# A change to a kernel

A Trainium2 kernel in Tile for eight cores. Each change is traced through the code before it is run; then its result is given, and at the end why.

## The inputs

From the reference program:

~~~python
D_MODEL = 1024
BATCH = 1
SEQ = 256
DEPTH = 2
D_MIX = D_MODEL
CONV_DIM = D_MIX // 4
CONV_K = 3
MLA_HEADS = 8
MLA_NOPE = 64
MLA_ROPE = 32
MLA_V = 64
MLA_Q_RANK = 384
MLA_KV_RANK = 256
LRU_DIM = D_MIX // 4
LRU_BLOCKS = 4
LRU_BW = LRU_DIM // LRU_BLOCKS
LRU_CONV_K = 4
LRU_C = 8.0
ROPE_THETA = 10000.0
Q_BLOCK = 128
D_FF = 3584
N_EXPERTS = 8
TOP_K = 2
N_DENSE = (DEPTH + 1) // 2
N_MOE = DEPTH // 2
DN_ALPHA = (2.0 * DEPTH) ** 0.25
DN_BETA = (8.0 * DEPTH) ** -0.25
LN_EPS = 1e-5
RMS_EPS = 1e-6
IN_SPLITS = (CONV_DIM, CONV_DIM, CONV_DIM, MLA_Q_RANK, MLA_KV_RANK, MLA_ROPE, LRU_DIM, LRU_DIM)
D_IN = sum(IN_SPLITS)
MIX_SPLITS = (CONV_DIM, MLA_HEADS * MLA_V, LRU_DIM)
kernel_name = "hymba_style_conv_mla_rglru_moe_encoder"
~~~

The reference program's inputs, by name, type and shape, before any split over the cores:

~~~text
x: bfloat16 [1, 256, 1024]
ln_in_g: bfloat16 [1024]
ln_in_b: bfloat16 [1024]
w_in: bfloat16 [2, 1024, 1952]
conv_w: bfloat16 [2, 3, 256]
q_norm_g: bfloat16 [2, 384]
w_uq: bfloat16 [2, 384, 768]
kv_norm_g: bfloat16 [2, 256]
w_ukv: bfloat16 [2, 256, 1024]
lru_conv_w: bfloat16 [2, 4, 256]
lru_conv_b: bfloat16 [2, 256]
lru_wa: bfloat16 [2, 2, 4, 64, 64]
lru_ba: bfloat16 [2, 2, 256]
lru_wi: bfloat16 [2, 2, 4, 64, 64]
lru_bi: bfloat16 [2, 2, 256]
lru_lam: bfloat16 [2, 2, 256]
mix_norm_g: bfloat16 [2, 1024]
w_out: bfloat16 [2, 1024, 1024]
ln1_g: bfloat16 [2, 1024]
ln1_b: bfloat16 [2, 1024]
dense_w_gate: bfloat16 [1, 1024, 3584]
dense_w_up: bfloat16 [1, 1024, 3584]
dense_w_down: bfloat16 [1, 3584, 1024]
moe_w_router: bfloat16 [1, 1024, 8]
moe_w_gate: bfloat16 [1, 8, 1024, 3584]
moe_w_up: bfloat16 [1, 8, 1024, 3584]
moe_w_down: bfloat16 [1, 8, 3584, 1024]
ln2_g: bfloat16 [2, 1024]
ln2_b: bfloat16 [2, 1024]
~~~

## The kernel

This version passes the check below.

~~~python
import ml_dtypes
import numpy as np
from concourse import bass, mybir
F32 = mybir.dt.float32
F16 = mybir.dt.float16
BF16 = mybir.dt.bfloat16
I32 = mybir.dt.int32
ALU = mybir.AluOpType
AF = mybir.ActivationFunctionType
AX = mybir.AxisListType
GROUPS = [list(range(8))]
ALL8 = ("core_a", "core_b", "hbm")
ALPHA = float((2.0 * 2) ** 0.25)
SCALE = float(96 ** -0.5)
def input_shard_spec():
    return {
        "x": (None, ALL8, None),
        "conv_w": (None, None, ALL8),
        "w_uq": (None, None, ALL8),
        "w_ukv": (None, None, ALL8),
        "lru_wa": (None, None, ("core_a", "core_b"), None, "hbm"),
        "lru_wi": (None, None, ("core_a", "core_b"), None, "hbm"),
        "lru_ba": (None, None, ALL8),
        "lru_bi": (None, None, ALL8),
        "lru_lam": (None, None, ALL8),
        "dense_w_gate": (None, None, ALL8),
        "dense_w_up": (None, None, ALL8),
        "dense_w_down": (None, ALL8, None),
        "moe_w_gate": (None, ALL8, None, None),
        "moe_w_up": (None, ALL8, None, None),
        "moe_w_down": (None, ALL8, None, None),
    }
def _consts():
    c = np.zeros((128, 1280), np.float32)
    c[:, 0:128] = 1.0 / 1024
    c[:, 128:256] = 1.0
    g = c[:, 256:384]
    g[0:64, 0:64] = 1.0 / 512
    g[64:96, 64:96] = 1.0 / 256
    g[96:128, 96:128] = 1.0 / 256
    c[:, 384:512] = np.arange(128, dtype=np.float32)[None, :]
    c[:, 512:640] = (np.arange(128)[:, None] < np.arange(128)[None, :]).astype(np.float32)
    pos = np.arange(256, dtype=np.float32)
    inv = np.float32(10000.0) ** (-np.arange(0, 32, 2, dtype=np.float32) / np.float32(32))
    ang = (pos[:, None] * inv[None, :]).astype(np.float32)
    cos, sin = np.cos(ang).T, np.sin(ang).T
    cc, ss = np.concatenate([cos, cos], 0), np.concatenate([-sin, sin], 0)
    c[0:32, 640:896], c[32:64, 640:896] = cc, ss
    c[64:96, 640:896] = cc * np.float32(SCALE)
    c[64:96, 896:1152] = ss * np.float32(SCALE)
    c[:, 1152:1280] = (np.arange(128)[:, None] // 4 == np.arange(128)[None, :] // 4) / 1024.0
    h = np.eye(128).astype(np.float16)
    return c, h, np.eye(128).astype(ml_dtypes.bfloat16)
def kernel(tc, ins, outs):
    nc = tc.nc
    V, S, G, T, Q = nc.vector, nc.scalar, nc.gpsimd, nc.tensor, nc.sync
    out = outs[0]
    cnp, hnp, bnp = _consts()
    cdr = nc.inline_tensor(cnp, "k_const_f32")
    hdr = nc.inline_tensor(hnp, "k_const_f16")
    bdr = nc.inline_tensor(bnp, "k_const_bf16")
    pid = Q.partition_id()
    own32 = pid * 32
    oth32 = (pid // 2) * 64 + (32 - (pid % 2) * 32)
    def sync_dep(a, b):
        tc.add_manual_dep(
            a.ins, b.ins.name,
            mybir.DependencyInfo(mybir.DependencyClass.Sync, mybir.DependencyReason.DATA),
            reason="pacing",
        )
    from contextlib import ExitStack
    with ExitStack() as es:
        wp = es.enter_context(tc.sbuf_pool(name="wp", bufs=1))
        cp = es.enter_context(tc.sbuf_pool(name="cp", bufs=1))
        bk = es.enter_context(tc.sbuf_pool(name="bk", bufs=1))
        pp = es.enter_context(tc.psum_pool(name="pp", bufs=8))
        def ps(dt=F32, n=512):
            return pp.tile([128, n], dt, name="psb", tag="psb")
        mxs = ExitStack()
        wk = mxs.enter_context(tc.sbuf_pool(name="mx", bufs=1))
        def r128(ap):
            return ap.rearrange("(k c) -> k c", c=128)
        xin = cp.tile([32, 1024], BF16, name="xin")
        Q.dma_start(out=xin[:], in_=ins["x"][0])
        identb = cp.tile([128, 128], BF16, name="identb")
        Q.dma_start(out=identb[:], in_=bdr[:, :])
        cones = cp.tile([128, 128], F32, name="cones")
        S.dma_start(out=cones[:], in_=cdr[:, 0:128])
        pr0 = cp.tile([16, 128], BF16, name="pr0")
        S.dma_start(out=pr0[0:8, :], in_=r128(ins["ln_in_g"][:]))
        S.dma_start(out=pr0[8:16, :], in_=r128(ins["ln_in_b"][:]))
        identh = cp.tile([128, 128], F16, name="identh")
        cf = cp.tile([128, 512], F32, name="cf")
        rope = wk.tile([128, 512], F32, name="rope")
        ropeo = wk.tile([64, 32], F32, name="ropeo")
        pr = cp.tile([128, 128], BF16, name="pr")
        pr2 = cp.tile([48, 128], BF16, name="pr2")
        epsb = cp.tile([128, 3], F32, name="epsb")
        for i, v in enumerate((1e-5, 1e-6, 1e-18)):
            V.memset(epsb[:, i:i + 1], v)
        V.memset(pr[:], 0.0)
        V.memset(pr2[:], 0.0)
        state = {"gate": None}
        def gate(inst):
            state["gate"] = inst
        def ld(out_ap, in_ap, q=None):
            d = (q or Q).dma_start(out=out_ap, in_=in_ap)
            if state["gate"] is not None:
                sync_dep(d, state["gate"])
            return d
        W = [dict() for _ in range(2)]
        def load_lat(l):
            win = ins["w_in"][l].rearrange("(k p) c -> p k c", p=128)
            W[l]["lat"] = []
            for i in range(2):
                t = wp.tile([128, 4, 704], BF16, name="lat%d_%d" % (l, i), tag="D%d" % (3 + i))
                ld(t[:, :, 0:672], win[:, 4 * i:4 * i + 4, 768:1440], Q)
                G.tensor_copy(t[:, :, 672:688], t[:, :, 656:672])
                G.tensor_copy(t[:, :, 688:704], t[:, :, 640:656])
                W[l]["lat"].append(t)
        def load_mixer(l, mid=None):
            w = W[l]
            win = ins["w_in"][l].rearrange("(k p) c -> p k c", p=128)
            z = w["z"] = wk.tile([128, 8, 224], BF16, name="z%d" % l)
            for j, o in ((4, own32 + 1696), (6, oth32 + 1696), (0, own32), (1, own32 + 256), (2, own32 + 512), (3, own32 + 1440)):
                if j == 2 and mid:
                    mid()
                ld(z[:, :, 32 * j:32 * j + 32], win[:, :, bass.ds(o, 32)])
            uq_ = w["uq"] = wk.tile([128, 3, 128], BF16, name="uq%d" % l)
            ld(uq_[:, :, 0:96], ins["w_uq"][l].rearrange("(k p) c -> p k c", p=128))
            w["ukv"] = wk.tile([128, 2, 128], BF16, name="ukv%d" % l)
            ld(w["ukv"][:], ins["w_ukv"][l].rearrange("(k p) c -> p k c", p=128))
            hb = (pid % 2) * 32
            for nm in ("lru_wa", "lru_wi"):
                t = wk.tile([96, 2, 32], BF16, name=nm + str(l))
                w[nm] = t
                G.memset(t[:], 0.0)
                src = ins[nm][l, :, 0].rearrange("d r c -> r d c")
                ld(t[0:32], src[bass.ds(hb, 32)])
                ld(t[64:96], src[bass.ds(32 - hb, 32)])
            G.tensor_copy(z[:, :, 160:192], z[:, :, 128:160])
            G.tensor_copy(uq_[:, :, 96:112], uq_[:, :, 80:96])
            G.tensor_copy(uq_[:, :, 112:128], uq_[:, :, 64:80])
        def load_wout(l, halves=(0, 1), mid=None):
            wo = ins["w_out"][l]
            W[l].setdefault("out", [])
            for i in halves:
                t = wp.tile([128, 4, 1024], BF16, name="wout%d_%d" % (l, i), tag="D%d" % (5 + i))
                W[l]["out"].append(t)
                if i == 0 and mid:
                    mid(t)
                    continue
                ld(t[0:64], wo[256 + 256 * i:512 + 256 * i].rearrange("(r p) d -> p r d", p=64))
                ld(t[64:96], wo[128 * i:128 * i + 128].rearrange("(r p) d -> p r d", p=32))
                ld(t[96:128], wo[768 + 128 * i:896 + 128 * i].rearrange("(r p) d -> p r d", p=32))
        load_lat(0)
        for j, o in ((0, own32), (2, oth32)):
            lcw_ = ins["lru_conv_w"][:, :, :].rearrange("l k c -> (l k) c")
            Q.dma_start(out=pr2[0:8, 32 * j:32 * j + 32], in_=lcw_[:, bass.ds(o, 32)])
            Q.dma_start(out=pr2[8:10, 32 * j:32 * j + 32], in_=ins["lru_conv_b"][:, bass.ds(o, 32)])
        Q.dma_start(out=ropeo[:], in_=cdr[0:64, bass.ds(own32 + 640, 32)])
        for j, nm in enumerate(("lru_ba", "lru_bi", "lru_lam")):
            G.dma_start(out=pr2[10 + 2 * j:12 + 2 * j, 0:64], in_=ins[nm][:, :, :].rearrange("l d c -> l (d c)"))
        G.dma_start(out=pr2[16:22, 64:96], in_=ins["conv_w"][:, :, :].rearrange("l k c -> (l k) c"))
        G.dma_start(out=pr2[32:38, :], in_=ins["q_norm_g"][:, :].rearrange("l (k c) -> (l k) c", c=128))
        G.dma_start(out=pr2[38:42, :], in_=ins["kv_norm_g"][:, :].rearrange("l (k c) -> (l k) c", c=128))
        def late_params():
            for i, nm in enumerate(("ln1_g", "ln1_b", "ln2_g", "ln2_b")):
                ld(pr[16 + 16 * i:32 + 16 * i, :], ins[nm][:, :].rearrange("l (k c) -> (l k) c", c=128))
            for l in range(2):
                mg = ins["mix_norm_g"][l]
                rows = pr[90 + 8 * l:98 + 8 * l, :]
                ld(rows[:, 0:64], mg[256:768].rearrange("(r c) -> r c", c=64))
                ld(rows[:, 64:96], mg[0:256].rearrange("(r c) -> r c", c=32))
                ld(rows[:, 96:128], mg[768:1024].rearrange("(r c) -> r c", c=32))
        def transpose_params():
            pt_ps = ps(BF16, 1024)
            T.transpose(pt_ps[0:128, 0:128], pr[:], identb[:])
            V.tensor_copy(pt[:], pt_ps[:, 0:128])
        wr = cp.tile([128, 8, 8], BF16, name="wr")
        qmask = cp.tile([128, 128], F32, name="qmask")
        gq = cp.tile([128, 256], BF16, name="gq")
        bq = cp.tile([128, 256], BF16, name="bq")
        gsrc = ins["moe_w_gate"][0, 0].rearrange("(k p) c -> p k c", p=128)
        usrc = ins["moe_w_up"][0, 0].rearrange("(k p) c -> p k c", p=128)
        dsrc = ins["moe_w_down"][0, 0].rearrange("(j p) c -> p j c", p=128)
        dg = wp.tile([128, 8, 448], BF16, name="dg", tag="D0")
        du = wp.tile([128, 8, 448], BF16, name="du", tag="D1")
        dd = wp.tile([112, 4, 1024], BF16, name="dd", tag="D2")
        mg_t, mu_t = {}, {}
        def load_ff(which, j, pool=None):
            ts, src, nm = ((mg_t, gsrc, "mg"), (mu_t, usrc, "mu"))[which]
            t = (pool or wp).tile([128, 8, 512], BF16, name="%s%d" % (nm, j))
            ts[j] = t
            for hf in range(2):
                ld(t[:, 4 * hf:4 * hf + 4, :], src[:, 4 * hf:4 * hf + 4, 512 * j:512 * j + 512])
        pt = cp.tile([128, 128], F32, name="pt")
        pt2 = cp.tile([128, 48], F32, name="pt2")
        pin = cp.tile([128, 16], F32, name="pin")
        x0 = wk.tile([128, 8, 32], F32, name="x0", tag="uu")
        def load_x0():
            xp_ = ps(BF16, 1024)
            for k in range(8):
                T.transpose(xp_[:, 32 * k:32 * k + 32], xin[:, 128 * k:128 * k + 128], identb[0:32, 0:32])
            V.tensor_copy(x0[:].rearrange("p k t -> p (k t)"), xp_[:, 0:256])
        def load_pin(after):
            pp_ = ps(BF16, 1024)
            T.transpose(pp_[:, 0:16], pr0[:], identb[0:16, 0:16])
            order(S.copy(pin[:], pp_[:, 0:16]), after)
        def params(mm, dve):
            order(V.tensor_copy(pr2[0:10, 32:64], pr2[0:10, 0:32]), dve)
            pt_ps = ps(BF16, 1024)
            order(T.transpose(pt_ps[0:128, 0:48], pr2[:], identb[0:48, 0:48]), mm)
            V.tensor_copy(pt2[:], pt_ps[:, 0:48])
        LN_EPS, RMS_EPS, TINY = (epsb[:, i:i + 1] for i in range(3))
        table = {"ins": None}
        def order(a, b):
            tc.add_manual_dep(
                a.ins, b.ins.name,
                mybir.DependencyInfo(mybir.DependencyClass.NoSync, mybir.DependencyReason.DATA),
                reason="activation table order",
            )
        def use_table(name, after=()):
            p = S.preload_act_table_set(name)
            for a in after:
                order(p, a)
            if table["ins"] is not None:
                order(p, table["ins"])
            table["ins"] = p
        def act(*a, **k):
            i = S.activation(*a, **k)
            if table["ins"] is not None:
                order(i, table["ins"])
            return i
        def power(dst, src, eps, p, scale=1.0):
            act(dst, src, AF.Ln, bias=eps, scale=scale)
            return act(dst, dst, AF.Exp, scale=p)
        LNT, TANHT = "natural_log_exp_and_others", "exp_and_others"
        use_table(LNT)
        ones_d = cones[:]
        ones1, gmask, iota, tri = (cf[:, 128 * i:128 * i + 128] for i in range(4))
        cosT, sinT = rope[64:96, 0:256], rope[64:96, 256:512]
        coso, sino = ropeo[0:32, :], ropeo[32:64, :]
        sp = cp.tile([64, 8], F32, name="sp")
        def decay_rates():
            lam = pt2[0:64, 14:16]
            nl, e, w1, d1, ln, mk = (cp.tile([64, 2], F32, name="sp%d" % i) for i in range(6))
            S.activation(nl[:], lam, AF.Abs)
            act(e[:], nl[:], AF.Exp, scale=-1.0)
            V.tensor_scalar(out=w1[:], in0=e[:], scalar1=1.0, scalar2=None, op0=ALU.add)
            V.tensor_scalar(out=d1[:], in0=w1[:], scalar1=1.0, scalar2=None, op0=ALU.subtract)
            V.tensor_scalar(out=mk[:], in0=d1[:], scalar1=0.0, scalar2=None, op0=ALU.is_equal)
            last = act(ln[:], w1[:], AF.Ln)
            V.tensor_add(ln[:], ln[:], mk[:])
            V.tensor_add(d1[:], d1[:], mk[:])
            V.reciprocal(d1[:], d1[:])
            V.tensor_mul(ln[:], ln[:], d1[:])
            V.tensor_mul(ln[:], ln[:], e[:])
            V.tensor_scalar(out=nl[:], in0=lam, scalar1=-1.0, scalar2=0.0, op0=ALU.mult, op1=ALU.max)
            V.tensor_add(ln[:], ln[:], nl[:])
            V.tensor_scalar(out=sp[:, 0:2], in0=ln[:], scalar1=2.0, scalar2=None, op0=ALU.mult)
            V.tensor_scalar(out=sp[:, 6:8], in0=ln[:], scalar1=-4.0, scalar2=None, op0=ALU.mult)
            V.tensor_scalar(out=sp[:, 2:6], in0=pt2[0:64, 10:14], scalar1=0.5, scalar2=None, op0=ALU.mult)
            return last
        xall = cp.tile([128, 8, 256], F16, name="xall", tag="ex0")
        lall = wk.tile([128, 8, 384], F16, name="lall")
        yall = wk.tile([128, 8, 32], F32, name="yall")
        def xchg(dst, src, stream, **kw):
            with tc.collective(replica_groups=GROUPS, shared_outs=[dst[:]], sems=1, stream=stream) as cc:
                inc = cc.remote_dma_broadcast_einops(dst[:], src[:], remote_sem=cc.sems[0], **kw)
                cc.wait_inc(cc.sems[0], inc, acquire=[dst[:]])
        def bc(ap, shape, axis):
            return ap.unsqueeze(axis).to_broadcast(shape)
        def layer_norm(r, g, b, nm, then=None, planes=None, mid=None):
            st = bk.tile([128, 2, 32], F32, name="ln_st")
            sq = bk.tile([128, 8, 32], F32, name="ln_sq")
            sqi = S.activation(sq[:], r[:], AF.Square)
            if mid:
                mid(sqi)
            V.tensor_reduce(out=st[:, 0, :], in_=r[:].rearrange("p k t -> p t k"), axis=AX.X, op=ALU.add)
            V.tensor_reduce(out=st[:, 1, :], in_=sq[:].rearrange("p k t -> p t k"), axis=AX.X, op=ALU.add)
            p_ = ps()
            T.matmul(p_[:, 0:64], ones_d, st[:].rearrange("p a t -> p (a t)"), start=True, stop=True)
            m2 = bk.tile([128, 2, 32], F32, name="ln_m2")
            S.activation(m2[:, 0], p_[:, 0:32], AF.Square)
            V.tensor_tensor(m2[:, 1], p_[:, 32:64], m2[:, 0], ALU.subtract)
            rs = bk.tile([128, 32], F32, name="ln_rs")
            last = power(rs[:], m2[:, 1], LN_EPS, -0.5)
            if then:
                use_table(then, [last])
            c = bk.tile([128, 8, 32], F32, name="ln_c")
            sh = [128, 8, 32]
            V.tensor_tensor(c[:], r[:], bc(p_[:, 0:32], sh, 1), ALU.subtract)
            V.tensor_tensor(c[:], c[:], bc(g, sh, 2), ALU.mult)
            V.tensor_tensor(c[:], c[:], bc(rs[:], sh, 1), ALU.mult)
            xh = bk.tile([128, 8, 32], F16, name="xh", bufs=2)
            state["ln"] = V.tensor_tensor(xh[:], c[:], bc(b, sh, 2), ALU.add)
            if planes is None:
                xo = bk.tile([128, 8, 32], F32, name="x_" + nm, tag="xres", bufs=2)
                G.tensor_tensor(xo[:], c[:], bc(b, sh, 2), ALU.add)
                return xo, xh
            xo = bk.tile([128, 8, 32], F32, name="x_" + nm, tag="xres", bufs=2)
            V.tensor_tensor(xo[:], c[:], bc(b, sh, 2), ALU.add)
            return xo, xh
        def mixer(l, x, xh, after_x, after_l, after_y, pre=None):
            w = W[l]
            xchg(xall, xh[:].rearrange("p k t -> p (k t)"), "x", repeat="R p f -> S p R f")
            xl = wk.tile([128, 8, 32], F16, name="xl")
            gate(state["ln"])
            after_x()
            xli = V.tensor_sub(xl[:], x[:], xh[:])
            lp = ps()
            for b in range(6):
                m = 128 if b < 5 else 64
                n = 0
                for pl in (xh, xl):
                    for k in range(8):
                        li = T.matmul(lp[0:m, 32 * b:32 * b + 32], w["lat"][k // 4][:, k % 4, 128 * b:128 * b + m], pl[:, k, :], start=(n == 0), stop=(n == 15))
                        n += 1
            if l == 0:
                params(li, xli)
            st = wk.tile([128, 2, 32], F32, name="lat_st")
            sq = wk.tile([128, 5, 32], F32, name="lat_sq", tag="uu")
            lpv = lp[:, 0:192].rearrange("p (b t) -> p b t", b=6)
            S.activation(sq[:, 0:3], lpv[:, 0:3], AF.Square, scale=float((1024 / 384) ** 0.5))
            S.activation(sq[:, 3:5], lpv[:, 3:5], AF.Square, scale=2.0)
            V.tensor_reduce(out=st[:, 0, :], in_=sq[:, 0:3].rearrange("p k t -> p t k"), axis=AX.X, op=ALU.add)
            V.tensor_reduce(out=st[:, 1, :], in_=sq[:, 3:5].rearrange("p k t -> p t k"), axis=AX.X, op=ALU.add)
            p_ = ps()
            T.matmul(p_[:, 0:64], ones_d, st[:].rearrange("p a t -> p (a t)"), start=True, stop=True)
            rs = wk.tile([128, 2, 32], F32, name="lat_rs")
            last = [power(rs[:].rearrange("p a t -> p (a t)"), p_[:, 0:64], RMS_EPS, -0.5)]
            if pre:
                last.append(pre())
            use_table(TANHT, last)
            ln_ = wk.tile([128, 6, 32], F32, name="lat_n", tag="rt")
            sh = [128, 3, 32]
            V.tensor_tensor(ln_[:, 0:3], lpv[:, 0:3], bc(pt2[:, 32 + 3 * l:35 + 3 * l], sh, 2), ALU.mult)
            sh2 = [128, 2, 32]
            V.tensor_tensor(ln_[:, 3:5], lpv[:, 3:5], bc(pt2[:, 38 + 2 * l:40 + 2 * l], sh2, 2), ALU.mult)
            V.memset(ln_[:, 5, :], 0.0)
            kr = wk.tile([32, 2, 32], F32, name="kr")
            V.tensor_tensor(kr[:, 0], lp[0:32, 160:192], coso, ALU.mult)
            V.tensor_tensor(kr[:, 1], lp[32:64, 160:192], sino, ALU.mult)
            V.tensor_add(ln_[0:32, 5], kr[:, 0], kr[:, 1])
            V.tensor_tensor(ln_[:, 0:3], ln_[:, 0:3], bc(rs[:, 0], sh, 1), ALU.mult)
            V.tensor_tensor(ln_[:, 3:5], ln_[:, 3:5], bc(rs[:, 1], sh2, 1), ALU.mult)
            lw = wk.tile([128, 2, 6, 32], F16, name="lw")
            V.tensor_copy(lw[:, 0], ln_[:])
            lwi = V.tensor_sub(lw[:, 1], ln_[:], lw[:, 0])
            xchg(lall, lw[:].rearrange("p a b t -> p (a b t)"), "l", repeat="R p f -> S p R f")
            gate(lwi)
            after_l()
            lv = lall[:].rearrange("p r (a b t) -> p r a b t", a=2, b=6)
            zA, zB = ps(), ps()
            for k in range(8):
                T.matmul(zB[0:96, 0:256], w["z"][:, k, 128:224], xall[:, :, 32 * k:32 * k + 32], start=(k == 0), stop=(k == 7))
            for k in range(8):
                T.matmul(zA[:, 0:256], w["z"][:, k, 0:128], xall[:, :, 32 * k:32 * k + 32], start=(k == 0), stop=(k == 7))
            Y = wk.tile([128, 256], F32, name="Y")
            t1, t2, t3, t4, t5, t6 = (wk.tile([128, 260], F32, name="mt%d" % i) for i in range(6))
            xp = wk.tile([96, 260], F32, name="xp")
            V.memset(xp[:, 0:1], 0.0)
            V.memset(xp[:, 257:260], 0.0)
            S.copy(xp[:, 1:257], zB[0:96, 0:256])
            xc = wk.tile([96, 256], F32, name="xc")
            xc16 = wk.tile([96, 256], F16, name="xc16")
            V.tensor_scalar(out=xc[:], in0=xp[:, 0:256], scalar1=pt2[0:96, 4 * l:4 * l + 1], scalar2=pt2[0:96, 8 + l:9 + l], op0=ALU.mult, op1=ALU.add)
            for k in range(1, 4):
                V.scalar_tensor_tensor(out=xc[:], in0=xp[:, k:k + 256], scalar=pt2[0:96, 4 * l + k:4 * l + k + 1], in1=xc[:], op0=ALU.mult, op1=ALU.add)
            S.copy(xc16[:], xc[:])
            gp = ps()
            T.matmul(gp[0:64, 0:256], w["lru_wa"][:].rearrange("p d c -> p (d c)"), xc16[:], start=True, stop=True)
            T.matmul(gp[0:64, 256:512], w["lru_wi"][:].rearrange("p d c -> p (d c)"), xc16[:], start=True, stop=True)
            ta, ti, sv, aa, sq2 = (t[0:64, 0:256] for t in (t1, t2, t3, t5, t6))
            uu = wk.tile([64, 256], F32, name="uu", tag="uu")
            th = [act(ta, gp[0:64, 0:256], AF.Tanh, scale=0.5, bias=sp[:, 2 + l:3 + l])]
            th += [act(sv, ta, AF.Tanh, scale=sp[:, l:l + 1], bias=sp[:, l:l + 1])]
            th += [act(ti, gp[0:64, 256:512], AF.Tanh, scale=0.5, bias=sp[:, 4 + l:5 + l])]
            th += [act(aa, ta, AF.Exp, scale=sp[:, 6 + l:7 + l], bias=sp[:, 6 + l:7 + l])]
            gl, gs, gt = t1[:, 0:256], t2[:, 0:256], t3[:, 0:256]
            r_ = slice(96, 128)
            S.copy(gl[r_, :], zA[r_, 0:256])
            S.activation(gs[r_, :], zA[r_, 0:256], AF.Square)
            V.tensor_scalar(out=gs[r_, :], in0=gs[r_, :], scalar1=0.044715, scalar2=1.0, op0=ALU.mult, op1=ALU.add)
            V.tensor_tensor(gs[r_, :], gs[r_, :], gl[r_, :], ALU.mult)
            th += [act(gt[r_, :], gs[r_, :], AF.Tanh, scale=0.7978845608028654)]
            V.scalar_tensor_tensor(out=uu[:], in0=ti, scalar=1.0, in1=xc[0:64, :], op0=ALU.add, op1=ALU.mult)
            V.scalar_tensor_tensor(out=uu[:], in0=aa, scalar=1.0, in1=uu[:], op0=ALU.add, op1=ALU.mult)
            A, B, cb, tc_ = t1, t2[:, 0:256], t3[:, 0:256], t4[:, 0:256]
            V.memset(A[64:96, 0:1], 0.0)
            V.memset(A[64:96, 257:260], 0.0)
            S.copy(B[64:96, :], zA[32:64, 0:256])
            V.tensor_tensor(A[64:96, 1:257], zA[64:96, 0:256], B[64:96, :], ALU.mult)
            S.copy(cb[64:96, :], zA[0:32, 0:256])
            cw = pt2[64:96, 16 + 3 * l:19 + 3 * l]
            V.tensor_scalar(out=tc_[64:96, :], in0=A[64:96, 0:256], scalar1=cw[:, 0:1], scalar2=None, op0=ALU.mult)
            for k in range(1, 3):
                V.scalar_tensor_tensor(out=tc_[64:96, :], in0=A[64:96, k:k + 256], scalar=cw[:, k:k + 1], in1=tc_[64:96, :], op0=ALU.mult, op1=ALU.add)
            G.tensor_tensor(Y[64:96, :], tc_[64:96, :], cb[64:96, :], ALU.mult)
            kps, qps, sws, vps = ps(), ps(), ps(), ps()
            n = 0
            for pl in range(2):
                for k in range(2):
                    T.matmul(kps[0:64, 0:256], w["ukv"][:, k, 0:64], lv[:, :, pl, 3 + k, :], start=(n == 0), stop=(n == 3))
                    n += 1
            for pl in range(2):
                T.matmul(kps[64:96, 0:256], identh[0:32, 0:32], lv[0:32, :, pl, 5, :], start=(pl == 0), stop=(pl == 1))
            n = 0
            for pl in range(2):
                for k in range(3):
                    T.matmul(qps[0:96, 0:256], w["uq"][:, k, 0:96], lv[:, :, pl, k, :], start=(n == 0), stop=(n == 5))
                    n += 1
            n = 0
            for pl in range(2):
                for k in range(3):
                    T.matmul(sws[64:96, 0:256], w["uq"][:, k, 96:128], lv[:, :, pl, k, :], start=(n == 0), stop=(n == 5))
                    n += 1
            kvc = wk.tile([128, 2, 8, 32], F16, name="kvc")
            for k in range(2):
                G.tensor_copy(kvc[:, k], lv[:, :, 0, 3 + k, :])
            for tb in range(2):
                for k in range(2):
                    T.matmul(vps[:, 64 * tb:64 * tb + 64], kvc[:, k, 4 * tb:4 * tb + 4, :].rearrange("p r t -> p (r t)"), w["ukv"][:, k, 64:128], start=(k == 0), stop=(k == 1))
            Kt = wk.tile([96, 256], F32, name="Kt", tag="Kt")
            Qt = wk.tile([96, 256], F32, name="Qt")
            rt = wk.tile([96, 256], F32, name="rt", tag="rt")
            S.copy(Kt[:], kps[0:96, 0:256])
            S.mul(Qt[0:64], qps[0:64, 0:256], SCALE)
            V.tensor_tensor(Qt[64:96], qps[64:96, 0:256], cosT, ALU.mult)
            V.tensor_tensor(rt[64:96], sws[64:96, 0:256], sinT, ALU.mult)
            qadd = V.tensor_add(Qt[64:96], Qt[64:96], rt[64:96])
            vs = wk.tile([128, 2, 64], F16, name="vs")
            S.copy(vs[:].rearrange("p a d -> p (a d)"), vps[:, 0:128])
            use_table(LNT, th)
            power(sq2, sv, TINY[0:64], 0.5)
            mx = wk.tile([128, 2], F32, name="mx")
            sm = wk.tile([128, 2], F32, name="sm")
            dgm = wk.tile([128, 2, 128], F16, name="dgm")
            P = [wk.tile([128, 256], F16, name="P%d" % b) for b in range(2)]
            for b in range(2):
                sc = ps()
                T.matmul(sc[:, 0:256], Qt[:, 128 * b:128 * b + 128], Kt[:], start=True, stop=True)
                V.tensor_reduce(out=mx[:, b:b + 1], in_=sc[:, 0:256], axis=AX.X, op=ALU.max, negate=True)
                act(P[b][:], sc[:, 0:256], AF.Exp, bias=mx[:, b:b + 1], accum_out=sm[:, b:b + 1])
                V.reciprocal(sm[:, b:b + 1], sm[:, b:b + 1])
                V.tensor_scalar(out=dgm[:, b], in0=identh[:], scalar1=sm[:, b:b + 1], scalar2=None, op0=ALU.mult)
            PT = [wk.tile([128, 256], F16, name="PT%d" % b) for b in range(2)]
            yp = ps()
            for kb in range(2):
                ptp = ps()
                for b in range(2):
                    T.matmul(ptp[:, 128 * b:128 * b + 128], P[b][:, 128 * kb:128 * kb + 128], dgm[:, b], start=True, stop=True)
                if kb:
                    S.copy(PT[kb][:], ptp[:, 0:256])
                else:
                    V.tensor_copy(PT[kb][:], ptp[:, 0:256])
            for kb in range(2):
                T.matmul(yp[0:64, 0:256], vs[:, kb], PT[kb][:], start=(kb == 0), stop=(kb == 1))
            yi = V.tensor_copy(Y[0:64, :], yp[0:64, 0:256])
            order(V.tensor_mul(uu[:], uu[:], sq2), qadd)
            h0, h1 = t5[96:128, 0:256], t6[96:128, 0:256]
            V.tensor_tensor_scan(h0, aa[0:32, :], uu[0:32, :], 0.0, ALU.mult, ALU.add)
            V.tensor_tensor_scan(h1[:, ::-1], aa[32:64, ::-1], uu[32:64, ::-1], 0.0, ALU.mult, ALU.add)
            V.scalar_tensor_tensor(out=gl[r_, :], in0=gt[r_, :], scalar=1.0, in1=gl[r_, :], op0=ALU.add, op1=ALU.mult)
            V.tensor_add(h0, h0, h1)
            V.scalar_tensor_tensor(out=Y[96:128, :], in0=h0, scalar=0.25, in1=gl[96:128, :], op0=ALU.mult, op1=ALU.mult)
            if l == 0:
                transpose_params()
            xchg(yall, Y, "y", rearrange="R p (S t) -> S p R t")
            ysq = wk.tile([128, 8, 32], F32, name="ysq", tag="rt")
            yg = wk.tile([128, 8, 32], F32, name="yg", tag="Kt")
            V.tensor_mul(ysq[:], yall[:], yall[:])
            gate(yi)
            after_y()
            G.tensor_tensor(yg[:], yall[:], bc(pt[:, 90 + 8 * l:98 + 8 * l], [128, 8, 32], 2), ALU.mult)
            ys = wk.tile([128, 32], F32, name="ys")
            V.tensor_reduce(out=ys[:], in_=ysq[:].rearrange("p k t -> p t k"), axis=AX.X, op=ALU.add)
            p_ = ps()
            T.matmul(p_[:, 0:32], gmask, ys[:], start=True, stop=True)
            yv = wk.tile([128, 32], F32, name="yv")
            power(yv[:], p_[:, 0:32], RMS_EPS, -0.5)
            yn = wk.tile([128, 8, 32], F16, name="yn")
            V.tensor_tensor(yn[:], yg[:], bc(yv[:], [128, 8, 32], 1), ALU.mult)
            op = ps()
            for b in range(8):
                for r in range(8):
                    T.matmul(op[:, 32 * b:32 * b + 32], w["out"][r // 4][:, r % 4, 128 * b:128 * b + 128], yn[:, r, :], start=(r == 0), stop=(r == 7))
            res = bk.tile([128, 8, 32], F32, name="res")
            V.scalar_tensor_tensor(out=res[:].rearrange("p k t -> p (k t)"), in0=x[:].rearrange("p k t -> p (k t)"), scalar=ALPHA, in1=op[:, 0:256], op0=ALU.mult, op1=ALU.add)
            return layer_norm(res, pt[:, 16 + 8 * l:24 + 8 * l], pt[:, 32 + 8 * l:40 + 8 * l], "a%d" % l, then=TANHT, planes=l or None)
        def reduce_scatter(pt16, x):
            fall = cp.tile([128, 8, 256], F16, name="fall", tag="ex1")
            with tc.collective(replica_groups=GROUPS, shared_outs=[fall[:]], sems=1, stream="f") as cc:
                inc = cc.remote_dma_broadcast_einops(
                    fall[:].rearrange("p r (b t) -> p r b t", b=8), pt16[:], remote_sem=cc.sems[0], rearrange="R p b (S t) -> S p R b t")
                cc.wait_inc(cc.sems[0], inc, acquire=[fall[:]])
            p_ = ps()
            for r in range(8):
                T.matmul(p_[:, 0:256], identh[:], fall[:, r, :], start=(r == 0), stop=(r == 7))
            res = bk.tile([128, 8, 32], F32, name="res")
            V.scalar_tensor_tensor(out=res[:].rearrange("p k t -> p (k t)"), in0=x[:].rearrange("p k t -> p (k t)"), scalar=ALPHA, in1=p_[:, 0:256], op0=ALU.mult, op1=ALU.add)
            return res
        def silu_mul(dst, g, u, tmp):
            i = act(tmp, g, AF.Tanh, scale=0.5)
            V.scalar_tensor_tensor(out=tmp, in0=tmp, scalar=1.0, in1=g, op0=ALU.add, op1=ALU.mult)
            V.scalar_tensor_tensor(out=dst, in0=tmp, scalar=0.5, in1=u, op0=ALU.mult, op1=ALU.mult)
            return i
        md = {}
        def load_down(i):
            md[i] = wp.tile([128, 4, 1024], BF16, name="md%d" % i, tag="D%d" % i)
            ld(md[i][:], dsrc[:, 4 * i:4 * i + 4, :])
        load_x0()
        x, xh = layer_norm(x0, pin[:, 0:8], pin[:, 8:16], "in", planes=1, mid=load_pin)
        half = []
        wo0 = ins["w_out"][0]
        load_mixer(0, lambda: gate(state["ln"]))
        def load_pieces(*ps_):
            for which, j, hf in ps_:
                ts, src, nm = ((mg_t, gsrc, "mg"), (mu_t, usrc, "mu"))[which]
                if j not in ts:
                    ts[j] = wp.tile([128, 8, 512], BF16, name="%s%d" % (nm, j))
                ld(ts[j][:, 4 * hf:4 * hf + 4, :], src[:, 4 * hf:4 * hf + 4, 512 * j:512 * j + 512])
        def seg0x():
            ld(identh[:], hdr[:, :])
            ld(rope[64:96, :], cdr[64:96, 640:1152])
            load_wout(0, (0,), half.append)
            ld(half[0][0:64], wo0[256:512].rearrange("(r p) d -> p r d", p=64))
        def seg0l():
            late_params()
            ld(cf[:, 0:256], cdr[:, 128:384])
            ld(half[0][64:96], wo0[0:128].rearrange("(r p) d -> p r d", p=32))
            ld(half[0][96:128], wo0[768:896].rearrange("(r p) d -> p r d", p=32))
            load_wout(0, (1,))
            ld(dg[:], ins["dense_w_gate"][0].rearrange("(k p) c -> p k c", p=128))
        def seg0y():
            ld(du[:], ins["dense_w_up"][0].rearrange("(k p) c -> p k c", p=128))
            ld(dd[:], ins["dense_w_down"][0].rearrange("(k p) c -> p k c", p=112))
            load_lat(1)
        def segE():
            load_mixer(1)
            load_wout(1)
            ld(cf[:, 256:512], cdr[:, 384:640])
            ld(wr[:], ins["moe_w_router"][0].rearrange("(k p) e -> p k e", p=128))
            ld(qmask[:], cdr[:, 1152:1280])
            for t, nm in ((gq, "ln2_g"), (bq, "ln2_b")):
                ld(t[:], ins[nm][1].rearrange("(q c) -> q c", q=4).unsqueeze(0).to_broadcast([32, 4, 256]))
            load_pieces((0, 0, 0))
        def segF():
            load_pieces((0, 0, 1), (1, 0, 0), (1, 0, 1), (0, 1, 0))
        def seg1x():
            load_pieces((0, 1, 1), (1, 1, 0))
        def seg1l():
            load_pieces((1, 1, 1), (0, 2, 0), (0, 2, 1), (1, 2, 0), (1, 2, 1), (0, 3, 0))
        def seg1y():
            load_pieces((0, 3, 1), (1, 3, 0), (1, 3, 1), (0, 4, 0), (0, 4, 1))
        x, xh = mixer(0, x, xh, seg0x, seg0l, seg0y, decay_rates)
        xchg(xall, xh[:].rearrange("p k t -> p (k t)"), "x", repeat="R p f -> S p R f")
        gate(state["ln"])
        segE()
        hT = bk.tile([112, 4, 256], F16, name="hT", tag="xt")
        for c in range(4):
            gu = ps()
            for o, wt in ((0, dg), (256, du)):
                for k in range(8):
                    T.matmul(gu[0:112, o:o + 256], wt[:, k, 112 * c:112 * c + 112], xall[:, :, 32 * k:32 * k + 32], start=(k == 0), stop=(k == 7))
            tmp = bk.tile([128, 256], F32, name="ftmp", tag="ftmp", bufs=2)
            last = silu_mul(hT[:, c], gu[0:112, 0:256], gu[0:112, 256:512], tmp[0:112])
        use_table(LNT, [last])
        part = bk.tile([128, 8, 256], F16, name="part")
        for b2 in range(4):
            dp = ps()
            for i in range(2):
                b = 2 * b2 + i
                for c in range(4):
                    T.matmul(dp[:, 256 * i:256 * i + 256], dd[:, c, 128 * b:128 * b + 128], hT[:, c], start=(c == 0), stop=(c == 3))
            fi = (V.tensor_copy if b2 % 2 else S.copy)(part[:, 2 * b2:2 * b2 + 2].rearrange("p a t -> p (a t)"), dp[:])
        gate(fi)
        segF()
        x, xh = layer_norm(reduce_scatter(part, x), pt[:, 48:56], pt[:, 64:72], "b0", planes=1)
        x, xh = mixer(1, x, xh, seg1x, seg1l, seg1y)
        mxs.close()
        wk = lk = es.enter_context(tc.sbuf_pool(name="lk", bufs=1, reuse_waits="tile"))
        wrf = cp.tile([128, 8, 8], F32, name="wrf")
        G.tensor_copy(wrf[:], wr[:])
        rp = ps()
        for k in range(8):
            T.matmul(rp[0:32, 0:8], x[:, k, :], wrf[:, k, :], start=(k == 0), stop=(k == 7))
        tp = ps(F16, 1024)
        for k in range(8):
            T.transpose(tp[0:32, 128 * k:128 * k + 128], xh[:, k, :], identh[:])
        xt = bk.tile([32, 1024], F16, name="xt", tag="xt")
        S.copy(xt[:, 0:512], tp[0:32, 0:512])
        V.tensor_copy(xt[:, 512:1024], tp[0:32, 512:1024])
        xg = cp.tile([128, 2, 1024], F16, name="xg", tag="ex0")
        xchg(xg, xt, "x", repeat="R (a h) c -> S (R a) h c", sizes=dict(h=2))
        m8 = wk.tile([32, 8], F32, name="m8")
        V.max(m8[:], rp[0:32, 0:8])
        nm1 = wk.tile([32, 2], F32, name="nm1")
        V.tensor_scalar(out=nm1[:, 0:1], in0=m8[:, 0:1], scalar1=-1.0, scalar2=None, op0=ALU.mult)
        ee = wk.tile([32, 16], F32, name="ee")
        act(ee[:, 0:8], rp[0:32, 0:8], AF.Exp, bias=nm1[:, 0:1])
        gates = wk.tile([32, 8], F32, name="gates")
        V.scalar_tensor_tensor(out=ee[:, 8:16], in0=rp[0:32, 0:8], scalar=m8[:, 1:2], in1=ee[:, 0:8], op0=ALU.is_ge, op1=ALU.mult, accum_out=nm1[:, 1:2])
        V.reciprocal(nm1[:, 1:2], nm1[:, 1:2])
        gi = V.tensor_scalar(out=gates[:], in0=ee[:, 8:16], scalar1=nm1[:, 1:2], scalar2=None, op0=ALU.mult)
        C = cp.tile([128, 2], F32, name="C")
        xchg(C, gates, "g", rearrange="R (a h) S -> S (R a) h", sizes=dict(h=2))
        gate(gi)
        xq = cp.tile([128, 256], F16, name="xq")
        ld(xq[:], xt[:].rearrange("t (q c) -> t q c", q=4))
        load_ff(1, 4)
        for j in (5, 6):
            load_ff(0, j, lk)
            load_ff(1, j, lk)
        for i in range(7):
            load_down(i)
        M = wk.tile([128, 2], F32, name="M")
        V.tensor_scalar(out=M[:], in0=C[:], scalar1=0.0, scalar2=None, op0=ALU.is_gt)
        sp_ = ps()
        T.matmul(sp_[:, 0:2], tri, M[:], start=True, stop=True)
        T.matmul(sp_[:, 2:4], ones1, M[:], start=True, stop=True)
        slot = wk.tile([128, 8], F32, name="slot")
        V.tensor_copy(slot[:, 4:8], sp_[:, 0:4])
        V.tensor_add(slot[:, 0:1], slot[:, 4:5], slot[:, 5:6])
        V.tensor_add(slot[:, 1:2], slot[:, 0:1], M[:, 0:1])
        cnt = wk.tile([128, 1], I32, name="cnt")
        V.tensor_add(cnt[:], slot[:, 6:7], slot[:, 7:8])
        V.tensor_scalar(out=slot[:, 2:4], in0=slot[:, 0:2], scalar1=128.0, scalar2=None, op0=ALU.subtract)
        pout = bk.tile([128, 2, 1024], F16, name="pout", tag="part")
        def route(so):
            s01 = wk.tile([128, 2, 128], F16, name="s01")
            sg = wk.tile([128, 2, 128], F16, name="sg")
            for h in range(2):
                V.tensor_scalar(out=s01[:, h], in0=iota, scalar1=slot[:, so + h:so + h + 1], scalar2=M[:, h:h + 1], op0=ALU.is_equal, op1=ALU.mult)
            for h in range(2):
                V.tensor_scalar(out=sg[:, h], in0=iota, scalar1=slot[:, so + h:so + h + 1], scalar2=C[:, h:h + 1], op0=ALU.is_equal, op1=ALU.mult)
            xe = wk.tile([128, 8, 128], F16, name="xe")
            for q in range(2):
                gp = ps()
                for i in range(4):
                    b = 4 * q + i
                    for h in range(2):
                        T.matmul(gp[:, 128 * i:128 * i + 128], xg[:, h, 128 * b:128 * b + 128], s01[:, h], start=(h == 0), stop=(h == 1))
                (V.tensor_copy if q else S.copy)(xe[:, 4 * q:4 * q + 4].rearrange("p a s -> p (a s)"), gp[:])
            gtp = ps(F16, 1024)
            for h in range(2):
                T.transpose(gtp[:, 128 * h:128 * h + 128], sg[:, h], identh[:])
            GT = wk.tile([128, 2, 128], F16, name="GT")
            V.tensor_copy(GT[:].rearrange("p h t -> p (h t)"), gtp[:, 0:256])
            return xe, GT
        xe, GT = route(0)
        fe = bk.tile([128, 1024], F16, name="fe", tag="xt")
        def scatter(o, d, GT, n, first):
            S.copy(fe[0:n, o:o + 256], d[0:n, 0:256])
            V.tensor_copy(fe[0:n, o + 256:o + 512], d[0:n, 256:512])
            for h in range(2):
                dp = ps()
                T.matmul(dp[:], GT[0:n, h], fe[0:n, o:o + 512], start=True, stop=True)
                dst = pout[:, h, o:o + 512]
                if first:
                    (V.tensor_copy if h else S.copy)(dst, dp[:])
                else:
                    V.tensor_add(dst, dst, dp[:])
        hts = (cp.tile([128, 16, 128], F16, name="hta", tag="ex1"), wk.tile([128, 12, 128], F16, name="htb"))
        def experts(n):
            for j2 in range(14):
                gu = ps()
                for o, wt in ((0, mg_t), (256, mu_t)):
                    for i in range(2):
                        j = 2 * j2 + i
                        for k in range(8):
                            T.matmul(gu[:, o + n * i:o + n * i + n], wt[j // 4][:, k, 128 * (j % 4):128 * (j % 4) + 128], xe[:, k, 0:n], start=(k == 0), stop=(k == 7))
                tmp = bk.tile([128, 256], F32, name="ftmp", tag="ftmp", bufs=2)
                silu_mul(hts[j2 // 8][:, 2 * (j2 % 8):2 * (j2 % 8) + 2, 0:n],
                         gu[:, 0:2 * n].rearrange("p (a s) -> p a s", a=2), gu[:, 256:256 + 2 * n].rearrange("p (a s) -> p a s", a=2),
                         tmp[:, 0:2 * n].rearrange("p (a s) -> p a s", a=2))
            for o in (0, 512):
                d = ps()
                for j in range(28):
                    T.matmul(d[0:n, :], hts[j // 16][:, j % 16, 0:n], md[j // 4][:, j % 4, o:o + 512], start=(j == 0), stop=(j == 27))
                scatter(o, d, GT, n, True)
        def overflow():
            xe, GT = route(2)
            d0, d1 = ps(), ps()
            hs = bk.tile([128, 512], F16, name="hs", tag="ln_sq")
            hT2 = bk.tile([128, 4, 128], F16, name="hT2", tag="ln_c")
            for j in range(7):
                g_, u_ = ps(), ps()
                for t_, wt in ((g_, mg_t), (u_, mu_t)):
                    for k in range(8):
                        T.matmul(t_[:], xe[:, k], wt[j][:, k, :], start=(k == 0), stop=(k == 7))
                for hf in range(2):
                    tmp = bk.tile([128, 256], F32, name="ftmp", tag="ftmp", bufs=2)
                    silu_mul(hs[:, 256 * hf:256 * hf + 256], g_[:, 256 * hf:256 * hf + 256], u_[:, 256 * hf:256 * hf + 256], tmp[:])
                htp = ps(F16, 1024)
                for i in range(4):
                    T.transpose(htp[:, 128 * i:128 * i + 128], hs[:, 128 * i:128 * i + 128], identh[:])
                V.tensor_copy(hT2[:].rearrange("p a s -> p (a s)"), htp[:, 0:512])
                for o, d in ((0, d0), (512, d1)):
                    for i in range(4):
                        T.matmul(d[:], hT2[:, i], md[j][:, i, o:o + 512], start=(j == 0 and i == 0), stop=(j == 6 and i == 3))
            scatter(0, d0, GT, 128, False)
            scatter(512, d1, GT, 128, False)
        n_routed = nc.values_load(cnt[0:1, 0:1], min_val=0, max_val=256)
        table["ins"] = None
        with tc.If(n_routed <= 96) as c96:
            experts(96)
        with c96.Else():
            experts(128)
        table["ins"] = None
        with tc.If(n_routed > 128):
            overflow()
        table["ins"] = None
        fall = cp.tile([128, 8, 256], F16, name="fall2", tag="ex1")
        xchg(fall, pout, "f", rearrange="R (S a) h (q c) -> S (a h q) R c", sizes=dict(q=4))
        use_table(LNT)
        p_ = ps()
        for r in range(8):
            T.matmul(p_[:, 0:256], identh[:], fall[:, r, :], start=(r == 0), stop=(r == 7))
        rq = bk.tile([128, 256], F32, name="res")
        st2 = wk.tile([128, 8], F32, name="st2")
        V.scalar_tensor_tensor(out=rq[:], in0=xq[:], scalar=ALPHA, in1=p_[:, 0:256], op0=ALU.mult, op1=ALU.add, accum_out=st2[:, 0:1])
        sqq = bk.tile([128, 256], F32, name="ln_sq")
        act(sqq[:], rq[:], AF.Square, accum_out=st2[:, 1:2])
        mp = ps()
        T.matmul(mp[:, 0:2], qmask[:], st2[:, 0:2], start=True, stop=True)
        V.tensor_copy(st2[:, 2:4], mp[:, 0:2])
        V.tensor_mul(st2[:, 4:5], st2[:, 2:3], st2[:, 2:3])
        V.tensor_sub(st2[:, 4:5], st2[:, 3:4], st2[:, 4:5])
        power(st2[:, 5:6], st2[:, 4:5], LN_EPS, -0.5)
        yq = bk.tile([128, 256], F32, name="ln_c")
        V.tensor_scalar(out=yq[:], in0=rq[:], scalar1=st2[:, 2:3], scalar2=st2[:, 5:6], op0=ALU.subtract, op1=ALU.mult)
        V.tensor_tensor(yq[:], yq[:], gq[:], ALU.mult)
        ob = bk.tile([128, 256], BF16, name="ob", tag="xt")
        V.tensor_tensor(ob[:], yq[:], bq[:], ALU.add)
        of = bk.tile([128, 8, 256], BF16, name="of", tag="part")
        xchg(of, ob, "o", repeat="R p c -> S p R c")
        Q.dma_start(out=out[0].rearrange("(r t) (q c) -> (t q) r c", r=8, q=4), in_=of[:])
~~~

## The check

Each version is built for the chip and then run in the instruction-level simulator with its race detector on. The run must end, and the outputs must be finite and agree with the reference within bounds. A version can fail by a data race, a semaphore race, a deadlock, NaN or inf, wrong values, a read of memory that it has not written, or a refusal by the build. The simulator fills memory that was never written with NaN and refuses most reads of bytes that still belong to an earlier tile. Tile gives a tile its slot at its first write; tiles of one tag take their slots in the order in which the code first writes them, while other ready work may be reordered; a deadlock over slots is found when the kernel is built.

## Change 1, to the kernel above

~~~diff
--- before.py
+++ after.py
@@ -526,12 +526,12 @@
             ld(rope[64:96, :], cdr[64:96, 640:1152])
             load_wout(0, (0,), half.append)
             ld(half[0][0:64], wo0[256:512].rearrange("(r p) d -> p r d", p=64))
+            ld(half[0][64:96], wo0[0:128].rearrange("(r p) d -> p r d", p=32))
         def seg0l():
-            late_params()
             ld(cf[:, 0:256], cdr[:, 128:384])
-            ld(half[0][64:96], wo0[0:128].rearrange("(r p) d -> p r d", p=32))
             ld(half[0][96:128], wo0[768:896].rearrange("(r p) d -> p r d", p=32))
             load_wout(0, (1,))
+            late_params()
             ld(dg[:], ins["dense_w_gate"][0].rearrange("(k p) c -> p k c", p=128))
         def seg0y():
             ld(du[:], ins["dense_w_up"][0].rearrange("(k p) c -> p k c", p=128))
@@ -545,15 +545,15 @@
             ld(qmask[:], cdr[:, 1152:1280])
             for t, nm in ((gq, "ln2_g"), (bq, "ln2_b")):
                 ld(t[:], ins[nm][1].rearrange("(q c) -> q c", q=4).unsqueeze(0).to_broadcast([32, 4, 256]))
-            load_pieces((0, 0, 0))
         def segF():
-            load_pieces((0, 0, 1), (1, 0, 0), (1, 0, 1), (0, 1, 0))
+            load_pieces((0, 0, 0), (0, 0, 1), (1, 0, 0), (1, 0, 1))
         def seg1x():
-            load_pieces((0, 1, 1), (1, 1, 0))
+            load_pieces((0, 1, 0), (0, 1, 1), (1, 1, 0))
         def seg1l():
-            load_pieces((1, 1, 1), (0, 2, 0), (0, 2, 1), (1, 2, 0), (1, 2, 1), (0, 3, 0))
+            load_pieces((1, 1, 1), (0, 2, 0), (0, 2, 1), (1, 2, 0), (1, 2, 1), (0, 3, 0), (0, 3, 1))
         def seg1y():
-            load_pieces((0, 3, 1), (1, 3, 0), (1, 3, 1), (0, 4, 0), (0, 4, 1))
+            load_pieces((1, 3, 0), (1, 3, 1), (0, 4, 0), (0, 4, 1), (1, 4, 0), (1, 4, 1))
+            load_down(0)
         x, xh = mixer(0, x, xh, seg0x, seg0l, seg0y, decay_rates)
         xchg(xall, xh[:].rearrange("p k t -> p (k t)"), "x", repeat="R p f -> S p R f")
         gate(state["ln"])
@@ -586,12 +586,12 @@
         rp = ps()
         for k in range(8):
             T.matmul(rp[0:32, 0:8], x[:, k, :], wrf[:, k, :], start=(k == 0), stop=(k == 7))
-        tp = ps(F16, 1024)
+        tp = [ps(F16, 1024) for _ in range(2)]
         for k in range(8):
-            T.transpose(tp[0:32, 128 * k:128 * k + 128], xh[:, k, :], identh[:])
+            T.transpose(tp[k // 4][0:32, 128 * (k % 4):128 * (k % 4) + 128], xh[:, k, :], identh[:])
         xt = bk.tile([32, 1024], F16, name="xt", tag="xt")
-        S.copy(xt[:, 0:512], tp[0:32, 0:512])
-        V.tensor_copy(xt[:, 512:1024], tp[0:32, 512:1024])
+        S.copy(xt[:, 0:512], tp[0][0:32, 0:512])
+        V.tensor_copy(xt[:, 512:1024], tp[1][0:32, 0:512])
         xg = cp.tile([128, 2, 1024], F16, name="xg", tag="ex0")
         xchg(xg, xt, "x", repeat="R (a h) c -> S (R a) h c", sizes=dict(h=2))
         m8 = wk.tile([32, 8], F32, name="m8")
@@ -609,11 +609,10 @@
         gate(gi)
         xq = cp.tile([128, 256], F16, name="xq")
         ld(xq[:], xt[:].rearrange("t (q c) -> t q c", q=4))
-        load_ff(1, 4)
         for j in (5, 6):
             load_ff(0, j, lk)
             load_ff(1, j, lk)
-        for i in range(7):
+        for i in range(1, 7):
             load_down(i)
         M = wk.tile([128, 2], F32, name="M")
         V.tensor_scalar(out=M[:], in0=C[:], scalar1=0.0, scalar2=None, op0=ALU.is_gt)
@@ -652,16 +651,16 @@
         xe, GT = route(0)
         fe = bk.tile([128, 1024], F16, name="fe", tag="xt")
         def scatter(o, d, GT, n, first):
-            S.copy(fe[0:n, o:o + 256], d[0:n, 0:256])
-            V.tensor_copy(fe[0:n, o + 256:o + 512], d[0:n, 256:512])
+            w = d.shape[1]
+            (V.tensor_copy if (o // 256) % 2 else S.copy)(fe[0:n, o:o + w], d[0:n, :])
             for h in range(2):
                 dp = ps()
-                T.matmul(dp[:], GT[0:n, h], fe[0:n, o:o + 512], start=True, stop=True)
-                dst = pout[:, h, o:o + 512]
+                T.matmul(dp[:, 0:w], GT[0:n, h], fe[0:n, o:o + w], start=True, stop=True)
+                dst = pout[:, h, o:o + w]
                 if first:
-                    (V.tensor_copy if h else S.copy)(dst, dp[:])
+                    (V.tensor_copy if h else S.copy)(dst, dp[:, 0:w])
                 else:
-                    V.tensor_add(dst, dst, dp[:])
+                    V.tensor_add(dst, dst, dp[:, 0:w])
         hts = (cp.tile([128, 16, 128], F16, name="hta", tag="ex1"), wk.tile([128, 12, 128], F16, name="htb"))
         def experts(n):
             for j2 in range(14):
@@ -675,11 +674,11 @@
                 silu_mul(hts[j2 // 8][:, 2 * (j2 % 8):2 * (j2 % 8) + 2, 0:n],
                          gu[:, 0:2 * n].rearrange("p (a s) -> p a s", a=2), gu[:, 256:256 + 2 * n].rearrange("p (a s) -> p a s", a=2),
                          tmp[:, 0:2 * n].rearrange("p (a s) -> p a s", a=2))
-            for o in (0, 512):
+            for o, w in ((0, 512), (512, 256), (768, 256)):
                 d = ps()
                 for j in range(28):
-                    T.matmul(d[0:n, :], hts[j // 16][:, j % 16, 0:n], md[j // 4][:, j % 4, o:o + 512], start=(j == 0), stop=(j == 27))
-                scatter(o, d, GT, n, True)
+                    T.matmul(d[0:n, 0:w], hts[j // 16][:, j % 16, 0:n], md[j // 4][:, j % 4, o:o + w], start=(j == 0), stop=(j == 27))
+                scatter(o, d[:, 0:w], GT, n, True)
         def overflow():
             xe, GT = route(2)
             d0, d1 = ps(), ps()
@@ -700,26 +699,27 @@
                 for o, d in ((0, d0), (512, d1)):
                     for i in range(4):
                         T.matmul(d[:], hT2[:, i], md[j][:, i, o:o + 512], start=(j == 0 and i == 0), stop=(j == 6 and i == 3))
-            scatter(0, d0, GT, 128, False)
-            scatter(512, d1, GT, 128, False)
+            scatter(0, d0[:], GT, 128, False)
+            scatter(512, d1[:], GT, 128, False)
         n_routed = nc.values_load(cnt[0:1, 0:1], min_val=0, max_val=256)
         table["ins"] = None
         with tc.If(n_routed <= 96) as c96:
             experts(96)
         with c96.Else():
+            table["ins"] = None
             experts(128)
-        table["ins"] = None
-        with tc.If(n_routed > 128):
-            overflow()
+            with tc.If(n_routed > 128):
+                table["ins"] = None
+                overflow()
         table["ins"] = None
         fall = cp.tile([128, 8, 256], F16, name="fall2", tag="ex1")
         xchg(fall, pout, "f", rearrange="R (S a) h (q c) -> S (a h q) R c", sizes=dict(q=4))
-        use_table(LNT)
+        st2 = wk.tile([128, 8], F32, name="st2")
+        use_table(LNT, [S.copy(st2[:, 6:7], pout[:, 0, 0:1])])
         p_ = ps()
         for r in range(8):
             T.matmul(p_[:, 0:256], identh[:], fall[:, r, :], start=(r == 0), stop=(r == 7))
         rq = bk.tile([128, 256], F32, name="res")
-        st2 = wk.tile([128, 8], F32, name="st2")
         V.scalar_tensor_tensor(out=rq[:], in0=xq[:], scalar=ALPHA, in1=p_[:, 0:256], op0=ALU.mult, op1=ALU.add, accum_out=st2[:, 0:1])
         sqq = bk.tile([128, 256], F32, name="ln_sq")
         act(sqq[:], rq[:], AF.Square, accum_out=st2[:, 1:2])
~~~

### Trace

1. Hunks in order.
 - seg0x/seg0l: rows 64:96 of `half[0]` (tag D5) load one segment earlier; `late_params()` moves after `load_wout(0, (1,))`.
 - segE to seg1y: the pieces shift later or earlier; mu4 moves into seg1y; `load_down(0)` (tag D0) moves into seg1y.
 - Router: `tp` becomes two PSUM tiles, tag psb.
 - After the gate: `load_ff(1, 4)` goes; `range(1, 7)`.
 - `scatter`: width from `d.shape[1]`, one engine per copy into `fe`.
 - `experts`: down projection in widths 512, 256, 256.
 - Control: overflow's If is nested in the Else; table resets move.
 - Tail: `st2` is created earlier, a copy of one `pout` column precedes the table preload.

2. `half[0][64:96]`. Does the tile exist in seg0x? `load_wout(0, (0,), half.append)` runs two lines before; for i == 0 it calls `mid(t)` and continues, so `half[0]` is wout0_0. Rows 0:64 and 64:96 are written in seg0x, 96:128 in seg0l, all before `w["out"]` is read after the y exchange. The source `wo0[0:128]` viewed as "(r p) d -> p r d" with p=32 gives [32, 4, 1024], the shape of the destination. Every byte has a writer.

3. `late_params`. The reader of `pr` is `transpose_params()`, called late in mixer 0, after `after_l()`. The move stays inside seg0l, so the loads still precede that read in code order and still follow `V.memset(pr[:], 0.0)`. Tile derives the waits from that order. `cf[:, 0:256]` still loads in seg0l, before `gmask` is read.

4. Expert pieces, counted by tile. mg0: both halves in segF. mu0: both in segF. mg1: both in seg1x. mu1: (1,1,0) in seg1x, (1,1,1) in seg1l. mg2 and mu2: seg1l. mg3: (0,3,0) and (0,3,1) in seg1l. mu3: seg1y. mg4 and mu4: seg1y. Indices 5 and 6 come from `load_ff(..., lk)`. That is 28 halves, none twice, none missing. mu4 was made from `wp` before with the same name and shape [128, 8, 512], through `(pool or wp)`; it is again made from `wp`, so the pool does not grow. `load_pieces` creates a tile only under `if j not in ts`, so the second half writes the same tile.

5. `load_down(0)` in seg1y. Can md0 take slot D0 while dg is needed? dg is [128, 8, 448] (7168 bytes per partition), md0 is 8192; the slot is already sized to the larger. dg's readers are the 8 matmuls per c, c = 0..3, of the dense block, all before `mixer(1, ...)`. The release waits for those; none of them waits on anything in layer 1, so there is no cycle. The name `dsrc` and the dict `md` are defined earlier than the call. `range(1, 7)` fills md1..md6, so md[0..6] all exist for `md[j // 4]`, j up to 27.

6. Router transposes. k = 0..3 writes `tp[0]` columns 0:512, k = 4..7 writes `tp[1]` columns 0:512. Middle trip: k = 4 gives column 0 of `tp[1]`; last: k = 7 gives 384:512. Each tile is 1024 F16, 2048 bytes, one bank. Copies read `tp[0][0:32, 0:512]` and `tp[1][0:32, 0:512]`, exactly the written columns; `xt` columns 0:512 and 512:1024 receive them in the former order. Live psb slots: rp, tp0, tp1, three of 8. The two readers, ScalarE and VectorE, now sit in different banks, which is the safe side of the Trainium skill's PSUM page on collisions. The 2-byte transpose writes 128-column even runs starting on 4-byte boundaries, where that page says each element lands at its own address.

7. `scatter`. Is `d` sliceable and shaped? The calls pass `d[:, 0:w]` or `d0[:]`, access patterns with second dimension 512 or 256; `d[0:n, :]` slices them, as `gl[r_, :]` does elsewhere. Engine choice: o = 0 gives 0, ScalarE; o = 512 gives 2 % 2 = 0, ScalarE; o = 768 gives 3 % 2 = 1, VectorE. `fe[0:n, o:o+w]` is written whole by one copy, then read as moving operand with K = n and width w. `dp[:, 0:w]` is written on all 128 partitions since GT[0:n, h] has 128 columns, and only 0:w is copied out. No unwritten PSUM column is read.

8. `experts` widths. Columns of `pout`: 0:512, 512:768, 768:1024, for h = 0 and 1, so all 2 × 1024 are written in either branch. Each `d` runs j = 0..27 with start at 0 and stop at 27, in a tile of its own; live at once are d and two or three dp, well under 8. Matmul operands: hts columns 0:n, md slice [128, w]; legal and at most one bank.

9. Nested If. n ≤ 96 takes experts(96); 97 to 128 takes experts(128) alone; above 128 takes experts(128) then overflow. That equals the old pairing. Can a slot be stuck? Inside the nested block `route(2)` makes new s01, sg, xe, GT in bufs=1 tags. Old s01 and sg are last read in route(0). Old xe and GT are last read, in code order, in experts(128), which precedes the nested If inside the same Else; nothing there waits on overflow. On the path through experts(96) the new tiles never come into being. hs and hT2 take ln_sq and ln_c, freed since layer 1's norm. PSUM inside: gp, gtp, then d0, d1, g_, u_, htp, dp, under 8 live after earlier releases. How the scheduler places a release across two nesting levels is not printed; the printed lines show no cycle.

10. Table state. `use_table` is not called in `experts` or `overflow`, so `table["ins"]` is None through both branches; the moved resets change nothing there. Tanh in the branches follows the exp_and_others preload of layer 1's norm. After the branches it is None again before `use_table(LNT, ...)`.

11. Tail copy. `S.copy(st2[:, 6:7], pout[:, 0, 0:1])`: ScalarE, SBUF to SBUF, [128, 1] on both sides, F16 read and F32 written. `pout[:, 0, 0:1]` is written in both branches by step 8. Column 6 of `st2` has no other user; columns 0 to 5 are written before their reads as before. `order(p, a)` makes the preload follow the copy, which cannot wait for the preload: no cycle. `of` in tag part gains one more reader to wait for, an early one. The exchange only reads `pout`, so two reads meet.

12. Weighing. No step yields a fault. The riskiest new access is the reuse of the xe and GT slots in the If nested in the Else; `experts(128)` standing before `with tc.If(n_routed > 128)` in that Else closes it, with the builder's handling of nested blocks the remaining doubt. The early md0 write is closed by dg's last read lying in the dense block. The forecast is a pass.

Verdict before the run: it passes the check (chance of passing: 84 in 100).

### Result

The version deadlocked.

~~~text
concourse.bass_interp.DeadlockException: Deadlock detected!
Tile xe_2674 (needed by I-2667, BassTileConditionalBlock from kernel.py::711) is waiting for a slot of tag 'xe' (without tag= or offset=, a tile's tag is its name) of pool 'lk' (bufs=1); all of that tag's slots are held by xe_1371.
If the tiles on a line above must be live at the same time, raise bufs= for their tag or give some of them another tag.
Core 0 deadlocked waiting for tile slot xe_2674 (space=SB, bytes=262144, tag=Some("xe_lk_1279")) in instruction I-2667
~~~

## Trying a fix

The message says that conditional block I-2667 needs tag xe's single slot for xe_2674, while xe_1371 holds it. `xe, GT = route(0)` makes the old tile outside. `experts(96)` and `experts(128)` read it, so its release follows the whole outer If/Else. The change put overflow's If inside the Else, where `route(2)` makes a new xe: the nested block waits for a slot freed only after the outer block. Formerly overflow's If came after it. GT has the same slip: `scatter` reads it in both arms. The old s01 and sg are last read before the block. A repair can let the nested arm refill xe and GT without a second slot. One pair, made outside and rewritten, keeps the nesting. Two new slots of 2048 and 512 bytes per partition would cost space.

~~~diff
--- before.py
+++ after.py
@@ -628,4 +628,6 @@
         V.tensor_scalar(out=slot[:, 2:4], in0=slot[:, 0:2], scalar1=128.0, scalar2=None, op0=ALU.subtract)
         pout = bk.tile([128, 2, 1024], F16, name="pout", tag="part")
+        xe = wk.tile([128, 8, 128], F16, name="xe")
+        GT = wk.tile([128, 2, 128], F16, name="GT")
         def route(so):
             s01 = wk.tile([128, 2, 128], F16, name="s01")
@@ -635,5 +637,4 @@
             for h in range(2):
                 V.tensor_scalar(out=sg[:, h], in0=iota, scalar1=slot[:, so + h:so + h + 1], scalar2=C[:, h:h + 1], op0=ALU.is_equal, op1=ALU.mult)
-            xe = wk.tile([128, 8, 128], F16, name="xe")
             for q in range(2):
                 gp = ps()
@@ -646,8 +647,6 @@
             for h in range(2):
                 T.transpose(gtp[:, 128 * h:128 * h + 128], sg[:, h], identh[:])
-            GT = wk.tile([128, 2, 128], F16, name="GT")
             V.tensor_copy(GT[:].rearrange("p h t -> p (h t)"), gtp[:, 0:256])
-            return xe, GT
-        xe, GT = route(0)
+        route(0)
         fe = bk.tile([128, 1024], F16, name="fe", tag="xt")
         def scatter(o, d, GT, n, first):
@@ -681,5 +680,5 @@
                 scatter(o, d[:, 0:w], GT, n, True)
         def overflow():
-            xe, GT = route(2)
+            route(2)
             d0, d1 = ps(), ps()
             hs = bk.tile([128, 512], F16, name="hs", tag="ln_sq")
~~~

The nested arm now claims no xe or GT slot. Its writes are ordered after the reads of `experts(128)`, as the outer tiles `fe` and `pout` already are in that arm. The first writes stay in `route(0)`, and the space total is unchanged. Tags s01, sg, ln_sq and ln_c are still claimed in the nested block, but their former tiles are last used before the outer block. The doubt left is a second slot fault at ftmp or psb, or one in the nested control flow. Chance of passing: 80 in 100.

The patched version passed the check.

The run confirms that one outer `xe` and `GT` pair ends the deadlock and that s01 and sg could stay inside `route`. It does not show that `GT` alone would have deadlocked, since both moves ran together, and the patched version was not run on a chip. The patch cures the fault for the check and keeps the nested If. The printed code shows no other place to mend.

## Why change 1 failed

The deciding rule is that Tile schedules an If as one unit and releases a tile only after all its accessors. A tile made and written before an If and read in its arms is therefore freed after the join, whatever the code order inside an arm. In the kernel before the change the overflow If stood after that join, so the releases of `xe` and `GT` came before it.

On a chip. The build stops while the instructions are being ordered, so no program exists and nothing reaches a chip.

The trace in hindsight. Step 9 went wrong. It found the exact place, asked "Can a slot be stuck?", and closed it with "`experts(128)`, which precedes the nested If inside the same Else; nothing there waits on overflow." That takes the last reader in code order as the release point, and overlooks that the release of a tile made and written outside falls at no point inside the Else.

"On the path through experts(96) the new tiles never come into being" argues from run time, whereas the deadlock over slots is found when the kernel is built. The step then conceded that release placement across nesting was not printed. With the rule that an If is one unit, the printed code sufficed: bufs=1, a holder made outside the outer If and read in both arms, and a new tile of that tag made in the nested If.

Step 12 repeats the error by saying that program order "closes it". The patched version passed with the other hunks of the change in place, among them the widths of step 8 and the early `load_down(0)` of step 5.

To carry over. When an allocation is put inside an arm of an If, directly or in a nested If, list each tag it takes. If all of a tag's slots are held by tiles made before the outermost If and still read or written in its arms, no release comes before the whole outer block, so the allocation inside cannot get a slot.
